# A change to a kernel

A Trainium2 kernel in raw Bass. Each change is traced through the code before it is run; then its result is given, and at the end why.

## The inputs

From the reference program:

~~~python
D_MODEL = 2048
BATCH = 1
SEQ = 256
DEPTH = 4
GRID_W = 64
CTX_LEN = 256
N_MIXERS = 3
EPS = 1e-6
F_GROUPS = 4
M_HEADS = 8
M_DQK = D_MODEL // (2 * M_HEADS)
M_DV = D_MODEL // M_HEADS
M_QK = M_HEADS * M_DQK
M_V = M_HEADS * M_DV
M_CHUNK = 64
M_IN = 2 * M_QK + 3 * M_V + 4 * M_HEADS
A_HEADS = 16
A_KV = 4
A_HD = 128
A_GROUP = A_HEADS // A_KV
A_Q = A_HEADS * A_HD
A_KVW = A_KV * A_HD
A_IN = 2 * A_Q + 2 * A_KVW
A_BLOCK = 128
A_ROT_AXIS = A_HD // 2
ROPE_THETA = 10000.0
N_FNET = (DEPTH + 2) // 3
N_MLSTM = (DEPTH + 1) // 3
N_ATTN = DEPTH // 3
DEPTH_2 = 1
N_HEADS = 16
HEAD_DIM = 64
N_KV = 4
HEADS_PER_KV = N_HEADS // N_KV
ATTN_WIDTH = N_HEADS * HEAD_DIM
KV_WIDTH = N_KV * HEAD_DIM
N_NSA_BRANCHES = 3
CMP_BLOCK = 32
CMP_STRIDE = 16
CMP_HIDDEN = 4 * HEAD_DIM
SEL_BLOCK = 64
N_SEL = 16
N_FORCED_LOCAL = 2
WINDOW = 512
Q_CHUNK = 32
FORCE_BONUS = 1e4
NEG_INF = -1e30
ROPE_THETA_2 = 500000.0
ROPE_DIM = HEAD_DIM // 4
HEAD_OUT_WIDTH = D_MODEL // N_HEADS
def setup_inputs(seed=0):
    out = dict(first_inputs(seed))
    for name, value in second_inputs(seed + 1).items():
        if name != "x":
            out[name + "_2"] = value
    return out
def setup_inputs(seed=0):
    import zlib
    import numpy as np
    out = dict(_drawn_inputs(seed))
    spreads = {}
    factors = {'norm_g': 3.314,
     'mlstm_hn': 8.0,
     'attn_qn': 8.0,
     'attn_kn': 8.0,
     'q_norm_g_2': 8.0,
     'k_norm_cmp_g_2': 8.0,
     'k_norm_slc_g_2': 8.0,
     'k_norm_swa_g_2': 8.0,
     'cmp_pos_emb_k_2': 8.0,
     'cmp_pos_emb_v_2': 6.128,
     'b_router_group_2': 8.0,
     'b_router_expert_2': 5.835}
    for name, (base, spread) in spreads.items():
        noise = np.random.default_rng([zlib.crc32(name.encode()), seed]).standard_normal(out[name].shape)
        drawn = base * np.exp(spread * noise) if base else spread * noise
        out[name] = __import__('jax').numpy.asarray(drawn.astype(out[name].dtype))
    for name, factor in factors.items():
        out[name] = (out[name] * factor).astype(out[name].dtype)
    return out
~~~

## The kernel

This version passes the check below. Parts that the changes do not touch are left out, as marked.

~~~python
import numpy as np
import concourse.bass as bass
from concourse import mybir
from contextlib import ExitStack
F32 = mybir.dt.float32
I32 = mybir.dt.int32
F32R = mybir.dt.float32r
BF16 = mybir.dt.bfloat16
ALU = mybir.AluOpType
ACT = mybir.ActivationFunctionType
AX = mybir.AxisListType.X
EPS = 1e-6
NB = 16
TWO_PI_A = 6.28125
TWO_PI_B = 0.0019350051879882812
TWO_PI_C = float(2 * np.pi - 6.28125 - 0.0019350051879882812)
# ... lines 17 to 24 stand in the diff
class Ledger:
    def __init__(self):
        self.known, self.now = {}, {}
    def up(self, sig, *names):
        sig.n += sig.step
        for name in names:
            self.now.setdefault(name, []).append((sig.sem, sig.n))
        return sig.sem, sig.step
    def at(self, *names):
        return [t for name in names for t in self.known[name]] if self.known else []
# ... lines 35 to 37 left out
    def last(self, sig):
        return [(sig.sem, sig.n)]
class Once:
    def __init__(self, engine):
        self.engine, self.seen = engine, {}
    def wait_ge(self, *tokens):
        for group in tokens:
            for sem, value in group:
                if value > self.seen.get(id(sem), 0):
                    self.seen[id(sem)] = value
                    self.engine.wait_ge(sem, value)
# ... lines 49 to 56 left out
def _program(nc, I, out, stack):
# ... lines 58 to 61 left out
    XD = nc.dram_tensor("xd", (NB, 128, 512), F32, kind="Internal").ap()
# ... lines 63 to 70 left out
    AR = sb("AR", [128, NAR])
    MOD = sb("MOD", [128, 4, 48, 2])
    ADAB = sb("ADAB", [128, 4, 48])
    NG = sb("NG", [128, 4, 16])
    IDN = sb("IDN", [128, 128])
    ONE = sb("ONE", [128, 128])
# ... lines 77 to 80 left out
    mm_done, hi_done, act_done = sig("mm_done"), sig("hi_done"), sig("act_done")
    lo_dve_done, lo_pool_done = sig("lo_dve_done"), sig("lo_pool_done")
    dve_done, ada_done, pool_done = sig("dve_done"), sig("ada_done"), sig("pool_done")
    w_landed = [sig(f"w{i}_landed", 16) for i in range(R)]
    adap_landed = [sig(f"adap{i}_landed", 16) for i in range(4)]
# ... lines 86 to 88 left out
    const_landed = {n: sig(f"const_{n}_landed", 16) for n in (
        "ident", "first", "gains", "c2", "ct0", "ct3", "mlstm", "attn", "masks", "pos", "nsa_c", "who", "w2", "kc",
        "vc", "ks", "kw", "moe")}
    every = [mm_done, hi_done, act_done, lo_dve_done, lo_pool_done, dve_done, ada_done, pool_done,
             x_stored, out_stored, *w_landed, *adap_landed, *adaw_landed, *x_landed, *const_landed.values()]
    L = Ledger()
    place = {}
    plan = {"src": [], "split": [], "raw": {}, "slots": [], "slot": [], "before": {}, "held": {}, "first": {},
            "slot4": {}, "ada": [], "sp": [], "ring": None, "wide": 0, "dve": set(), "done": False, "ready": False}
    SQR = [AR[:, NAR - 512 * (i + 1):NAR - 512 * i] for i in range(2)]
    MOR = [AR[:, NAR - 1024 + 256 * i:NAR - 768 + 256 * i] for i in range(4)]
    RS = AR[:, NAR - 1536:NAR - 1024]
# ... lines 101 to 107 left out
    def carver(end=NAR - 1536):
        at = [0]
        def carve(size, shape=None, **kw):
            at[0] += size
            assert at[0] <= end, at
            ap = AR[:, at[0] - size:at[0]]
            return ap.rearrange(shape, **kw) if shape else ap
        return carve
    cv = carver()
    F_Z = [cv(512) for _ in range(4)]
# ... lines 118 to 124 stand in the diff
    M_O = cv(1024, "p (t n) -> p t n", t=4)
    M_C = cv(512)
    M_HH = cv(1024, "p (t n) -> p t n", t=4)
    M_P = [cv(1536) for _ in range(2)]
# ... lines 129 to 193 left out
    def F_ORDER():
        gates = [(kind, n) for n in range(NB) for kind in ("gate", "mul")]
# ... lines 196 to 202 left out
    def mod(tag, part, j):
        return ("mod", 0, part, j // 4) if tag == 0 and part < 2 else ("mod", tag, part)
# ... lines 205 to 213 left out
        return plan["slot"][p] if plan["slot"] else 0
    c2 = SML[:, 0:32]
    S2 = c2.rearrange("p (k v) -> p k v", v=2)
# ... lines 217 to 223 stand in the diff
        turn = {"acc": 0, "wrk": 0}
        kept = []
        def bank(b, job):
# ... lines 227 to 231 left out
        def acc(job, keep=False):
            turn["acc"] += 1
            if kept == [(turn["acc"] - 1) % 4]:
                turn["acc"] += 1
            if keep:
                kept[:] = [(turn["acc"] - 1) % 4]
            return bank((turn["acc"] - 1) % 4, job)
# ... lines 239 to 256 left out
        def project(job, sources, n, rhs, ready):
            ps = acc(job)
            numbers = weights(job, sources)
            K = 8 * len(numbers)
            for q, s in enumerate(numbers):
# ... lines 262 to 271 left out
                i.then_inc(*L.up(mm_done, ("used", s), *([("full", job)] if c == K - 1 else [])))
# ... lines 273 to 275 left out
        def tproject(job, sources, tag, cols):
            tbs = range(cols[0] // 128, cols[1] // 128)
            banks = [acc((*job, tb)) for tb in tbs]
            for q, s in enumerate(weights(job, [p for src in sources for p in halves(src)])):
# ... lines 280 to 282 left out
                for tb, ps in zip(tbs, banks):
                    t = slice(128 * tb, 128 * tb + 128)
# ... lines 285 to 287 left out
                        e.matmul(ps[:], HH_[:, c, t], wh[:, k, :], start=c == 0, stop=False)
                        e.matmul(ps[:], HH_[:, c, t], wl[:, k, :], start=False, stop=False)
                        i = e.matmul(ps[:], HL_[:, c, t], wh[:, k, :], start=False, stop=c == 15)
# ... lines 291 to 296 stand in the diff
                w.wait_ge(L.at(("sq", tag, k)))
                i = e.matmul(ps[:, 0:n], ONE[:], SQR[k % 2][:, 0:n], start=False, stop=k == 15)
            i.then_inc(*L.up(mm_done, ("full", ("stat", tag))))
        def outproject(src, tag, cols, sq=None):
# ... lines 301 to 304 left out
            if sq:
                statistics(tag, sq[1] - sq[0])
        def adap(c, pieces):
            for m in pieces:
                wa = ADAP[m % 4].rearrange("p (k n) -> p k n", k=2)
                ps = wrk(("adr", c)) if m == 0 else place[("adr", c)]
                w.wait_ge(L.at(("adap", 8 * c + m)))
                for k in range(2):
                    i = e.matmul(ps[0:2, :], S2[:, 2 * m + k, :], wa[:, k, :], start=m + k == 0, stop=m == 7 and k == 1)
                i.then_inc(*L.up(mm_done, ("adap_used", 8 * c + m), *([("full", ("adr", c))] if m == 7 else [])))
        def adap_turn(c):
            ps = wrk(("adt", c))
            w.wait_ge(L.at(("adrow", c)))
# ... lines 318 to 324 stand in the diff
                for k in range(4):
                    i = e.matmul(ps[:, 128 * k:128 * k + 128], S2[:, 4 * q + k, v:v + 1].to_broadcast([128, 128]),
                                 IDN[:], start=True, stop=True)
                i.then_inc(*L.up(mm_done, ("full", ("sc", v, q))))
        def fnet(tag, jj, cols):
            a0, b0 = cols
            tbs = list(range(a0 // 128, b0 // 128))
            def dft(g):
                banks = [acc(("dft", tag, g, tb)) for tb in tbs]
                for q, s in enumerate(weights(("dft", tag), halves(I["dft_d"]) if g == 0 else [])):
# ... lines 335 to 337 left out
                    for tb, ps in zip(tbs, banks):
                        t = slice(128 * tb, 128 * tb + 128)
# ... lines 340 to 345 left out
                    i.then_inc(*L.up(mm_done, ("full", ("dft", tag, g, q)), *([("used", s)] if g == 3 else [])))
            def mix(g):
                w.wait_ge(L.at(("ab", tag, g), f"ct{tag}"))
                pairs = list(enumerate(zip(tbs[0::2], tbs[1::2])))
                for i in range(2):
                    ps = wrk(("mix", tag, g, i))
                    for s, blocks in pairs:
                        for at, n, part in ((0, 129, 0), (129, 127, 1)):
                            for tc, tb in enumerate(blocks):
                                m = e.matmul(ps[:, 256 * s + at:256 * s + at + n],
                                             f_ab(tag, g, tb)[part][:, 128 * i:128 * i + 128],
                                             F_CT[:, tc, at:at + n], start=tc == 0, stop=tc == 1)
                    m.then_inc(*L.up(mm_done, ("full", ("mix", tag, g, i))))
                ps = wrk(("mid", tag, g))
                for s, blocks in pairs:
                    for tc, tb in enumerate(blocks):
                        m = e.matmul(ps[0:1, 129 * s:129 * s + 129], f_ab(tag, g, tb)[1][:, 0:1], F_CT[:, tc, 0:129],
# ... lines 363 to 390 stand in the diff
                hproject(("q", h), I["m_q"][h], 1)
            def k_(h):
                hproject(("k", h), I["m_k"][h], 1)
# ... lines 394 to 407 left out
            i.then_inc(*L.up(mm_done, ("full", ("gt",))))
            for h in range(8):
                qk = M_QK[h % 2]
                for d in range(2):
# ... lines 412 to 414 left out
                    e.matmul(ps[:], IDN[0:40, row:row + 1].to_broadcast([40, 128]), M_C[0:40, :], start=True,
                             stop=True).then_inc(*L.up(mm_done, ("full", ("cb", h, d))))
                for k in range(4):
# ... lines 418 to 420 left out
                    e.matmul(ps[:, 0:512 - c0], qk[:, 1, 128 * k:128 * k + 128], qk[:, 0, c0:512], start=True,
                             stop=True).then_inc(*L.up(mm_done, ("full", ("S", h, k)), ("qk_used", h)))
                    if k == 0:
                        z_(h, 0)
                    elif k == 1 and h < 7:
                        z_(h, 1)
                    elif k == 2 and h < 7:
                        q_(h + 1)
                    elif k == 3 and h < 7:
                        k_(h + 1)
                for tb in range(4):
                    for d in range(2):
# ... lines 433 to 439 left out
                        i.then_inc(*L.up(mm_done, ("full", ("pv", h, tb, d)), ("p_used", h), ("v_used", h)))
# ... lines 441 to 444 left out
                for b in range(2):
# ... lines 446 to 450 left out
                    i.then_inc(*L.up(mm_done, ("full", ("mt", h, b)), ("hh_used", h)))
        def attn():
            tproject(("av",), I["a_v"], 2, ALL)
            def rope(job, n):
                p1 = wrk(("r1", *job))
                w.wait_ge(L.at(("sq", *job)))
                e.matmul(p1[:, 0:n], ONE[:], A_SQ[:, 0:n], start=True, stop=True).then_inc(
                    *L.up(mm_done, ("full", ("r1", *job))))
                p2 = wrk(("r2", *job))
                w.wait_ge(L.at(("qg", *job), "attn"))
                e.matmul(p2[:, 0:256], A_ROT, A_QG[:, n - 256:n], start=True, stop=True).then_inc(
                    *L.up(mm_done, ("full", ("r2", *job))))
# ... lines 463 to 471 left out
            def scores(h):
                w.wait_ge(L.at(("rope", "aq", h), ("rope", "ak", h // 4)))
                for tb in range(2):
                    ps = wrk(("as", h, tb))
                    e.matmul(ps[:], A_QT[h % 2][:, 128 * tb:128 * tb + 128], A_KT[:, h // 4, :], start=True,
                             stop=True).then_inc(*L.up(mm_done, ("full", ("as", h, tb)), ("qt_used", h)))
            def turn_rows(h):
                for i_ in range(2):
# ... lines 480 to 485 left out
                    i.then_inc(*L.up(mm_done, ("full", ("at", h, i_)), ("pm_used", h)))
            def values(h):
# ... lines 488 to 493 left out
                i.then_inc(*L.up(mm_done, ("full", ("ao", h)), ("pt_used", h)))
# ... lines 495 to 508 left out
        def nsa():
            c = LAT
            def rope(job, n=256):
                p1 = wrk(("r1", *job))
                w.wait_ge(L.at(("sq", *job), "nsa_c"))
# ... lines 514 to 535 left out
            i.then_inc(*L.up(mm_done, ("full", ("gtr",))))
# ... lines 537 to 542 left out
            for i in range(2):
                for hb in range(2):
                    ps = acc(("hid", i, hb))
                    w.wait_ge(L.at(("mv", i)))
                    for half, p in enumerate(weights(("n_w1", i, hb), halves(I["n_w1"][i, hb]), raw=True)):
# ... lines 548 to 552 left out
                        m.then_inc(*L.up(mm_done, ("wfree", p), ("full", ("hid", i, hb)), "mv_used"))
                if i == 0:
# ... lines 555 to 560 left out
                    m.then_inc(*L.up(mm_done, ("full", ("kc2",))))
                else:
# ... lines 563 to 569 left out
                    m.then_inc(*L.up(mm_done, ("full", ("vc2",)), ("w2_used",)))
# ... lines 571 to 574 left out
            def pool_out(n):
# ... lines 576 to 588 left out
                m.then_inc(*L.up(mm_done, ("full", ("po", n)), *([("wfree", p)] if n % 4 == 3 else [])))
# ... lines 590 to 600 left out
            for tb in range(2):
                for par in range(2):
# ... lines 603 to 608 left out
                    m.then_inc(*L.up(mm_done, ("full", ("cs", tb, par))))
                go(2)
            ob = None
            for h in range(16):
# ... lines 613 to 615 left out
                for tb in range(2):
# ... lines 617 to 622 left out
                    m.then_inc(*L.up(mm_done, ("full", ("ns", h, tb))))
# ... lines 624 to 630 left out
                m.then_inc(*L.up(mm_done, ("full", ("na", h))))
# ... lines 632 to 637 left out
                m.then_inc(*L.up(mm_done, ("full", ("nb", h)), ("np_used", h)))
# ... lines 639 to 647 left out
                e.matmul(ob[b:b + 64, 0:256], N_VC[0:15, g, :], N_PT[0:15, 3, :], start=False,
                         stop=True).then_inc(*L.up(mm_done, ("full", ("no", h - h % 2)), ("npt_used", h)))
                if h % 2:
                    kept.clear()
                    for i in range(2):
# ... lines 653 to 655 left out
                        e.matmul(ps[:, 0:256], N_WHO[64 * i:64 * i + 64, blk, :], N_OT[64 * i:64 * i + 64, :],
                                 start=True, stop=True).then_inc(*L.up(mm_done, ("full", ("nh", hh)), ("ot_used", blk)))
# ... lines 658 to 660 left out
        def moe():
# ... lines 662 to 671 left out
            m.then_inc(*L.up(mm_done, ("full", ("rt",))))
# ... lines 673 to 678 left out
            m.then_inc(*L.up(mm_done, ("full", ("ct",))))
            for n in range(32):
                x = n // 2
                if n % 2 == 0:
                    ps = wrk(("sp", x))
                    w.wait_ge(L.at("e_cr"))
                    e.matmul(ps[:, 0:256], IDN[0:16, x:x + 1].to_broadcast([16, 128]), E_CR[0:16, :], start=True,
                             stop=True).then_inc(*L.up(mm_done, ("full", ("sp", x))))
# ... lines 687 to 703 left out
        statistics("fin", 256)
# ... lines 705 to 710 left out
    def scalar_program(e):
# ... lines 712 to 738 left out
        def root(tag, n):
            ps = place[("stat", tag)]
            w.wait_ge(L.at(("full", ("stat", tag))))
            e.activation(RS[:, 0:n], ps[:, 0:n], ACT.Sqrt, bias=EPSC[:], scale=1.0 / 2048).then_inc(
                *L.up(act_done, ("root", tag), ("free", ("stat", tag))))
        def modnorm(tag, before, cols, free):
            root(before, cols[1] - cols[0])
            cut_to(plan["first"][tag] + NP)
            both = len(segments(cols)) == 2
            for j in range(NB):
# ... lines 749 to 756 stand in the diff
                    sh = MOD[:, tag, j, v:v + 1]
                    w.wait_ge(L.at(("mo", tag, m), mod(tag, 0, j)), L.at(*free))
                    e.activation(HH_[:, j, a:b], mo, ACT.Identity, bias=sh, scale=1.0).then_inc(
# ... lines 760 to 764 left out
        def square(tag, n, cols, src_cols=None):
            a, b = cols
            if n >= 2:
                w.wait_ge(L.at(("sum", tag, n - 2)))
            w.wait_ge(L.at(("x", tag, n)))
            e.activation(SQR[n % 2][:, 0:b - a], YT[:, n, a:b], ACT.Square, scale=1.0).then_inc(
                *L.up(act_done, ("sq", tag, n)))
# ... lines 772 to 776 left out
        def outproject(tag, sq, free):
            w.wait_ge(L.at(*free))
            lag = 3 if tag in (0, 1) else 1
            for n in range(NB):
                along(("out", tag, n))
                if n >= lag:
                    square(tag, n - lag, sq)
            for n in range(NB - lag, NB):
                square(tag, n, sq)
# ... lines 786 to 789 left out
        def adap_row(c):
            w.wait_ge(L.at(("full", ("adr", c))))
            if c >= 2:
                w.wait_ge(L.at(("full", ("adt", c - 2))))
            e.activation(ROWS[c % 2], place[("adr", c)][0:2, :], ACT.Copy, scale=1.0).then_inc(
                *L.up(act_done, ("adrow", c), ("free", ("adr", c))))
# ... lines 796 to 814 left out
        for n in range(NB):
            square("x0", n, ALL)
        load_pieces(-1)
        adap_row(0)
        def fnet(tag, before, jj, cols, free):
# ... lines 820 to 822 left out
            for kind, n in F_ORDER():
                if kind == "dft":
                    if tag == 3 or n == 3:
                        transformed(tag, n, tbs)
                elif kind == "mix":
                    for i in range(2):
# ... lines 829 to 832 left out
                            w.wait_ge(L.at(("sd", tag, n - 1, i)))
                        e.activation(F_Q[i][:, 0:ns, 1:128], ps[:, 0:256 * ns].rearrange("p (s t) -> p s t", s=ns)[:, :, 129:256],
                                     ACT.Copy, scale=MSK[:] if i == 0 else 1.0).then_inc(
# ... lines 836 to 843 stand in the diff
                split_y(tag, n, cols, [])
            outproject(tag, cols, [("y", tag, 15)])
        def mlstm():
            modnorm(1, 0, ALL, [("full", ("out", 0, 15))])
            along(("m_g",))
            r = slice(0, 40)
# ... lines 850 to 860 left out
            e.activation(M_E1[r], M_E1[r], ACT.Ln, bias=ONE[r, 0:1], scale=1.0).then_inc(*L.up(act_done, "m_ln"))
# ... lines 862 to 890 left out
            for h in range(8):
# ... lines 892 to 897 left out
                for k in range(4):
                    if k == 0:
                        z_(2 * h)
                    elif k == 1 and h < 7:
                        z_(2 * h + 1)
                    elif k == 2 and h < 7:
                        q_(h + 1)
                    elif k == 3 and h < 7:
# ... lines 906 to 999 left out
        def nsa():
# ... lines 1001 to 1007 left out
            def rope_in(job, src, gain, free, n=256, ends=()):
                w.wait_ge(L.at("nsa_c"), L.at(*free))
                e.activation(N_SQ[:, 0:n], src, ACT.Square, scale=1.0).then_inc(*L.up(act_done, ("sq", *job)))
# ... lines 1011 to 1164 left out
        fnet(0, "x0", 0, ALL, [])
# ... lines 1166 to 1168 left out
        nsa()
        moe()
    def vector_program(e):
# ... lines 1172 to 1178 stand in the diff
            e.tensor_tensor(o, a, b, op).then_inc(*done(*names))
        def ts(o, a, s1, s2, op0, op1, *names):
            e.tensor_scalar(o, a, s1, s2, op0, op1).then_inc(*done(*names))
        def scaled(o, a, s, op, *names):
            e.tensor_scalar(o, a, s, None, op).then_inc(*done(*names))
        def stt(o, a, s, b, op0, op1, *names):
            e.scalar_tensor_tensor(out=o, in0=a, scalar=s, in1=b, op0=op0, op1=op1).then_inc(*done(*names))
# ... lines 1186 to 1189 left out
        def order(*event):
            if not plan["ready"]:
                plan["sp"].append(event)
        def cut_to(n):
            while cut[0] < min(n, len(plan["split"])):
                s = cut[0]
                cut[0] += 1
                order("cut", s)
# ... lines 1198 to 1204 left out
        def ada_block(l, b, sides=(0, 1)):
            for half in sides:
                a = ada[0]
                ada[0] += 1
                k = slice(1024 * half, 1024 * half + 1024)
                if not plan["ready"]:
                    plan["ada"].append(I["ada_w"][l, b, :, k])
                order("ada", a)
                x = ADAW[plan_ada_slot(a)]
                vs = both(l, b)
                w.wait_ge(L.at(("adaw", a)))
                for v in vs:
                    w.wait_ge(L.last(ada_done))
                    o = JUNK[:].bitcast(BF16)[:, 0:1024] if v != vs[-1] else x
                    m = MOD[:, l, b, v:v + 1]
                    e.tensor_tensor_reduce(out=o, in0=x, in1=SCB[:, v, k], scale=1.0, scalar=m if half else 0.0,
                                           op0=ALU.mult, op1=ALU.add, accum_out=m).then_inc(
                        *L.up(ada_done, ("ada_used", a)))
# ... lines 1223 to 1243 stand in the diff
                bg(1)
        def rstd(before, n):
            w.wait_ge(L.at(("root", before)))
# ... lines 1247 to 1255 stand in the diff
            for v in range(2):
                w.wait_ge(L.at(("full", ("adt", g))))
# ... lines 1258 to 1271 stand in the diff
                first_rows(0)
            rstd(before, cols[1] - cols[0])
            cut_to(plan["first"][tag] + NP)
            segs = segments(cols)
            late = []
            def low(m, j, a, b, v):
# ... lines 1278 to 1280 left out
                stt(HL_[:, j, a:b], MOR[m % 4][:, 0:b - a], MOD[:, tag, j, v:v + 1], HHF[:, j, a:b], ALU.add,
                    ALU.subtract, ("h", tag, j), ("hm", tag, m))
            for j in range(NB):
                if tag == 0 and j % 4 == 0:
                    if j:
                        for x in late:
                            low(*x)
                        late.clear()
                        first_rows(j // 4)
                    first_scales(j // 4)
                w.wait_ge(L.at(mod(tag, 1, j)))
                for i, ((a, b), v) in enumerate(segs):
# ... lines 1293 to 1296 left out
                    stt(MOR[m % 4][:, 0:b - a], YT[:, j, a:b], MOD[:, tag, 16 + j, v:v + 1],
# ... lines 1298 to 1303 left out
        def gate(job, dst, tmp, *names):
            w.wait_ge(L.at(("tanh", job)))
            stt(dst, tmp, 1.0, place[job][:, 0:tmp.shape[1]], ALU.add, ALU.mult, ("free", job), *names)
        def split_y(tag, n, cols):
            if n % 3 != 2:
                a, b = cols
                w.wait_ge(L.at(("yh", tag, n)))
                tt(HL_[:, n, a:b], YT[:, n, a:b], HHF[:, n, a:b], ALU.subtract, ("ys", tag, n))
        def square_sum(tag, n):
            w.wait_ge(L.at(("sq", tag, n)), L.last(dve_done))
            if n == 0:
                copy(RA, SQR[0][:, 0:256], ("sum", tag, n))
            else:
                tt(RA, RA, SQR[n % 2][:, 0:256], ALU.add, ("sum", tag, n))
        def outproject(tag, cols):
# ... lines 1319 to 1321 left out
            for n in range(NB):
                job = ("out", tag, n)
                for m in range(0 if n == 0 else n + 2, min(n + 3, NB)):
                    order("reload", tag, m, cols)
                along(job)
                w.wait_ge(L.at(("full", job), ("xr", tag, n)))
                for (a, b), v in segments(cols):
                    if tag == "nsa":
                        g = 0.5
                    else:
                        w.wait_ge(L.at(("mod", tag, 2)))
                        g = MOD[:, tag, 32 + n, v:v + 1]
                    stt(YT[:, n, a:b], place[job][:, a - a0:b - a0], g, YT[:, n, a:b], ALU.mult, ALU.add,
                        ("x", tag, n), ("free", job))
                if n >= 2 and tag in (2, 3, "nsa"):
                    square_sum(tag, n - 2)
# ... lines 1338 to 1344 stand in the diff
        w.wait_ge(L.last(dve_done))
        scaled(c2, SML[:, 32:64], 0.5, ALU.mult, "s2")
        for v in range(2):
            for q in (0, 2):
                w.wait_ge(L.at(("full", ("sc", v, q))))
                copy(SCB[:, v, 512 * q:512 * q + 512], place[("sc", v, q)][:], ("scb", v, q), ("free", ("sc", v, q)))
        w.wait_ge(L.last(dve_done), L.at("const", "first"), L.at(*(("scb", v, q) for v in range(2) for q in (1, 3))))
        def fnet(tag, before, jj, cols):
# ... lines 1353 to 1360 left out
            def apart(g):
                for i in range(2):
# ... lines 1363 to 1365 left out
                    tt(F_SD[i][:, 0, 0:ns, :], even, q, ALU.add)
                    tt(F_SD[i][:, 1, 0:ns, :], even, q, ALU.subtract, ("sd", tag, g, i), ("free", ("mix", tag, g, i)))
                w.wait_ge(L.at(("full", ("mid", tag, g))))
            def mul(n):
# ... lines 1370 to 1375 left out
                tt(y[:, :, 0:129], near, z[:, :, 0:129], ALU.mult, ("y", tag, n))
                tt(y[:, :, 129:256], far[:, :, 127:0:-1], z[:, :, 129:256], ALU.mult, ("y", tag, n))
                if b == 2:
                    w.wait_ge(L.last(dve_done))
                    tt(y[0:1, :, 0:129], mid, z[0:1, :, 0:129], ALU.mult, ("y", tag, n))
                    tt(y[0:1, :, 129:256], mid[:, :, 127:0:-1], z[0:1, :, 129:256], ALU.mult, ("y", tag, n),
                       ("free", ("mid", tag, g)))
            for kind, n in F_ORDER():
# ... lines 1384 to 1404 stand in the diff
        def mlstm():
            modnorm(1, 0, ALL)
            w.wait_ge(L.at("mlstm"))
# ... lines 1408 to 1410 left out
            r = slice(0, 40)
# ... lines 1412 to 1416 left out
            tt(M_LF[r], M_LF[r], M_E1[r], ALU.subtract)
# ... lines 1418 to 1420 left out
            for o, d1, op1 in ((M_CU, M_E1, ALU.add), (M_MX, M_IG, ALU.max)):
                e.tensor_tensor_scan(o[0:8], M_LF[0:8], d1[0:8], 0.0, ALU.add, op1).then_inc(*done())
                e.tensor_tensor_scan(o[32:40, 0:256][:, ::-1], M_LF[32:40, 0:256][:, ::-1],
                                     d1[32:40, 0:256][:, ::-1], 0.0, ALU.add, op1).then_inc(*done())
                w.wait_ge(L.last(dve_done))
                e.tensor_tensor_scan(o[32:40, 256:512][:, ::-1], M_LF[32:40, 256:512][:, ::-1],
                                     d1[32:40, 256:512][:, ::-1], o[32:40, 0:1], ALU.add, op1).then_inc(*done())
                w.wait_ge(L.last(dve_done))
            tt(M_C[r], M_CU[r], M_MX[r], ALU.subtract, "m_c")
            tt(M_IG[r], M_IG[r], M_CU[r], ALU.subtract, "m_a")
            w.wait_ge(L.at(("xst", 0)))
            def z_(n):
                along(("z", n))
                bg(2)
# ... lines 1435 to 1444 left out
            bg(2)
            along(("k", 0))
            bg(4)
# ... lines 1448 to 1451 left out
            for h in range(8):
# ... lines 1453 to 1455 left out
                for k in range(4):
                    c0 = 0 if k < 2 else 256
                    for d in range(2):
                        p = M_P[d][:, M_PC[k]:M_PC[k] + 512 - c0]
                        ts(p, place[("cb", h, d)][:, c0:512], M_ACOL[:, k, 32 * d + h:32 * d + h + 1], 0.0,
                           ALU.add, ALU.min, ("pt", h, k, d), *([("free", ("cb", h, d))] if k == 3 else []))
                for k in range(4):
                    for d in range(2):
# ... lines 1464 to 1466 left out
                        tt(p, p, place[("S", h, k)][:, 0:512 - c0], ALU.mult, ("p", h, k, d), ("free", ("S", h, k)))
                    if k == 0:
                        z_(2 * h)
                    elif k == 1 and h < 7:
                        z_(2 * h + 1)
                    elif k == 2 and h < 7:
                        along(("q", h + 1))
                        bg(2)
                    elif k == 3 and h < 7:
# ... lines 1476 to 1604 left out
        def gainnorm(tag, before, gain, dst, free=()):
# ... lines 1606 to 1807 left out
        def moe():
# ... lines 1809 to 1859 left out
            for n in range(32):
# ... lines 1861 to 1873 left out
                else:
                    tt(YT[:, n - 16, 0:256], g, u, ALU.mult, ("gu", n), ("tg_used", n))
            for n in range(16, 32):
                if n % 3 != 2:
                    w.wait_ge(L.at(("yh", "moe", n)))
                    tt(FL[:, n - 16, :], YT[:, n - 16, 0:256], FHF[:, n - 16, :], ALU.subtract, ("ys", "moe", n))
            for n in range(NB):
                job = ("out", "moe", n)
                order("reload", "moe", n, LAT)
                along(job)
                w.wait_ge(L.at(("full", job), ("xr", "moe", n)))
                stt(YT[:, n, 256:512], place[job][:, 0:256], 0.5, YT[:, n, 256:512], ALU.mult, ALU.add,
                    ("x", "moe", n), ("free", job))
        cut_to(NP - 1)
        fnet(0, "x0", 0, ALL)
# ... lines 1889 to 1893 left out
    def gpsimd_program(e):
# ... lines 1895 to 1912 left out
        def square_sum(tag, n, width):
            r = (RS if width == 512 else RA)[:, 0:width]
            w.wait_ge(L.at(("sq", tag, n)), L.last(pool_done))
            if n == 0:
                e.tensor_copy(r, SQR[0][:, 0:width]).then_inc(*done(("sum", tag, n)))
            else:
                e.tensor_tensor(r, r, SQR[n % 2][:, 0:width], ALU.add).then_inc(*done(("sum", tag, n)))
# ... lines 1920 to 1933 left out
        def outproject(tag, sq):
            for n in range(NB):
                along(("out", tag, n))
                if n >= 3 and sq == 512:
                    square_sum(tag, n - 3, sq)
            if sq == 512:
                square_sum(tag, 13, sq)
        load("ident", (IDN[:], "ident"))
        e.memset(ONE[:], 1.0).then_inc(*done("const"))
        e.memset(EPSC[:], EPS).then_inc(*done("const"))
        load("first", (ADAB[:], "ada_b"), (NG[:], "norm_g"))
        e.memset(MSK[:], 1.0).then_inc(*done())
        w.wait_ge(L.last(pool_done))
# ... lines 1947 to 1954 stand in the diff
                if kind == "dft":
                    if n == 0:
                        cut_to(plan[("dft", tag)][0] + NP)
                elif kind == "gate":
                    along(("gate", tag, n))
                elif kind == "split":
# ... lines 1961 to 1965 left out
        def mlstm():
# ... lines 1967 to 1969 left out
            def vo(h):
                along(("vo", h))
                w.wait_ge(L.at(("oe", h)))
                e.tensor_scalar(M_O[:], M_O[:], 0.5, 0.5, ALU.mult, ALU.add).then_inc(*done(("oe2", h)))
# ... lines 1974 to 1976 left out
            for h in range(8):
# ... lines 1978 to 1986 left out
                for k in range(4):
                    if k == 0:
                        along(("z", 2 * h))
                    elif k == 1 and h < 7:
                        along(("z", 2 * h + 1))
                    elif k == 2 and h < 7:
                        along(("q", h + 1))
                    elif k == 3 and h < 7:
# ... lines 1995 to 2025 left out
        def nsa():
# ... lines 2027 to 2067 left out
            def pool(n):
# ... lines 2069 to 2072 left out
                for i in range(n // 2 + 1):
                    nxt = (a, b)[i % 2]
                    w.wait_ge(L.last(pool_done))
                    e.tensor_tensor(nxt[:, 16:272], cur[:, 16:272], cur[:, 16 - k:272 - k], ALU.add).then_inc(
# ... lines 2077 to 2084 left out
            def go(n):
                for _ in range(n):
                    if fill:
                        kind, *x = fill.pop(0)
                        if kind == "merge":
                            along(("n_m", x[1], x[0]))
                        elif kind == "pool":
# ... lines 2092 to 2123 left out
        load("ct3", (F_CT, "dft_t"))
# ... lines 2125 to 2127 left out
    def sync_program(e):
        w = Once(e)
        at = [plan["split"][plan["first"][3]], 0]
# ... lines 2131 to 2142 left out
        def load_ada(limit):
            while at[1] < min(limit, len(plan["ada"])):
                a = at[1]
                at[1] += 1
                if plan_ada_before(a) is not None:
                    w.wait_ge(L.at(("ada_used", plan_ada_before(a))))
                s = plan_ada_slot(a)
                e.dma_start(ADAW[s], plan["ada"][a]).then_inc(*L.up(adaw_landed[s], ("adaw", a)))
        e.dma_start(c2, I["c2"]).then_inc(*L.up(const_landed["c2"], "c2"))
        def load_adap(m):
            if m >= 4:
                w.wait_ge(L.at(("adap_used", m - 4)))
            e.dma_start(ADAP[m % 4], I["ada_p"][m]).then_inc(*L.up(adap_landed[m % 4], ("adap", m)))
        for q in range(4):
            for n in range(4 * q, 4 * q + 4):
                e.dma_start(YT[:, n, :], I["xt"][n]).then_inc(
# ... lines 2159 to 2167 stand in the diff
                p = plan["split"][x[0]]
                passed.update(("wfree", q) for q in range(p + 1))
                load_pieces()
            elif kind == "ada":
# ... lines 2172 to 2177 stand in the diff
                tag, n, (a, b) = x
                w.wait_ge(L.at(("h", "moe", n) if tag == "moe" else ("ys", tag, n)))
                if old[tag] is not None:
                    w.wait_ge(L.at(("xst", old[tag])))
# ... lines 2182 to 2192 left out
    def plan_ada_slot(a):
        return a % 4 if a < NINIT else a % 2
    def plan_ada_before(a):
        if a < 4:
            return None
        return a - 4 if a < NINIT + 2 else a - 2
    def N_FILL():
        order = []
        for n in range(8):
            order += [("merge", 2 * n, 0), ("merge", 2 * n + 1, 0), ("pool", n)]
        for n in range(NB):
            order += [("merge", n, 1), ("out", n)]
        return order
    def place_pieces():
# ... lines 2207 to 2215 left out
        for p, ring in enumerate(plan["slots"]):
            s = min(ring, key=lambda x: (newest.get(x, -1), x))
            if s == 4 and p >= moe_first and here[4] < nsa_first:
                plan["before"][p] = ("npt_used", 15)
            elif s in here:
                plan["before"][p] = ("wfree", here[s])
            else:
                plan["before"][p] = ("ada_used", NADA - 5 + s) if s > 2 else None
            here[s], newest[s] = p, plan["held"].get(p, p)
# ... lines 2225 to 2248 left out
def _wide(w):
    return _blocks(np.concatenate([w, np.zeros((w.shape[0], 128 - w.shape[1]), w.dtype)], 1))[0]
def _rows(w, kk=4):
    k, m = w.shape
    return np.ascontiguousarray(w.reshape(k // 128 // kk, kk, 128, m).transpose(0, 2, 1, 3)).reshape(
        k // 128 // kk, 128, kk * m)
# ... lines 2255 to 2257 left out
def _fourier_order():
    one = np.concatenate([np.arange(256), [256], 511 - np.arange(255)])
    return np.concatenate([512 * g + one for g in range(4)])
def _constants():
    C = {}
    f = np.float32
    C["ident"] = np.eye(128, dtype=f)
# ... lines 2265 to 2267 left out
    cd = np.concatenate([cosd, sind], 1).reshape(4, 128, 512).transpose(1, 0, 2).reshape(128, 2048)
# ... lines 2269 to 2272 left out
    m = np.concatenate([ct[:, 0:129], st[:, 1:128]], 1).reshape(2, 128, 256).transpose(1, 0, 2)
# ... lines 2274 to 2282 left out
    ang = np.concatenate([rr[:, None] * freqs, cc[:, None] * freqs], -1)
# ... lines 2284 to 2305 left out
    full = np.zeros((128, 128))
    C["masks"] = np.concatenate([full, low, full, low, low, low], 1).astype(f)
    C["idx4"] = np.broadcast_to(np.array([4.0, 3.0, 2.0, 1.0], f), (128, 4)).copy()
    return {k: np.ascontiguousarray(v) for k, v in C.items()}
def layout(x, c, ctx, c_ctx, ada_w, ada_b, norm_g, fnet_w_gate, fnet_w_out, mlstm_w_in,
# ... lines 2311 to 2315 left out
           w_expert_gate_2, w_expert_up_2, w_expert_down_2):
    A = _constants()
    con = np.ascontiguousarray
# ... lines 2319 to 2325 stand in the diff
    o = _fourier_order()
    A["f_gate"] = np.stack([_blocks(w[:, o]) for w in fnet_w_gate])
    A["f_out"] = np.stack([_blocks(w[o]) for w in fnet_w_out])
# ... lines 2329 to 2332 left out
    A["m_vo"] = np.stack([_rows(np.concatenate([v[:, 256 * h:256 * h + 256],
# ... lines 2334 to 2337 left out
    for at, src in ((0, 0), (64, 8), (32, 16), (96, 24)):
# ... lines 2339 to 2348 left out
    A["a_v"] = _rows(w[:, 2560:3072])
# ... lines 2350 to 2352 left out
    A["gains"] = con(np.concatenate([_col(final_g), _col(attn_norm_g_2[0]), _col(ffn_norm_g_2[0])], 1))
    w = w_in_2[0]
    at = [0]
# ... lines 2356 to 2362 left out
    A["n_v"] = _rows(np.concatenate([vs, vw], 1))
# ... lines 2364 to 2366 left out
    two = lambda v_: np.concatenate([v_, v_])
# ... lines 2368 to 2374 left out
    A["w2"] = con(np.concatenate([k2[0], k2[0], k2[1], k2[1], v2[0], v2[1]], 1))
# ... lines 2376 to 2381 left out
    A["r_w"] = _wide(np.concatenate([w_router_group_2[0], w_router_expert_2[0]], 1))
# ... lines 2383 to 2390 left out
def kernel(**inputs):
# ... lines 2392 to 2395 left out
    aps = {k: nc.dram_tensor(k, a.shape, mybir.dt.from_np(a.dtype), kind="ExternalInput").ap()
# ... lines 2397 to 2402 left out
~~~

## The check

Each version is built for the chip and then run in the instruction-level simulator with its race detector on. The run must end, and the outputs must be finite and agree with the reference within bounds. A version can fail by a data race, a semaphore race, a deadlock, NaN or inf, wrong values, a read of memory that it has not written, or a refusal by the build. The simulator fills memory that was never written with NaN and refuses most reads of bytes that still belong to an earlier tile.

## Change 1, to the kernel above

~~~diff
--- before.py
+++ after.py
@@ -17,8 +17,8 @@
 PI_F = 3.1415925
 NAR = 10768
 R, NP = 5, 3
-NINIT = 24
-NADA = NINIT + 320
+NINIT = 32
+NADA = NINIT + 304
 class Sig:
     def __init__(self, sem, step=1):
         self.sem, self.step, self.n = sem, step, 0
@@ -118,7 +118,7 @@
     F_TMP = [cv(512) for _ in range(2)]
     F_SD = [cv(516, "p (c s n) -> p c s n", c=2, s=2) for _ in range(2)]
     F_Q = [cv(258, "p (s n) -> p s n", s=2) for _ in range(2)]
-    F_CT = AR[:, 7168:7680].rearrange("p (c n) -> p c n", c=2)
+    F_CT = AR[:, 6668:7180].rearrange("p (c n) -> p c n", c=2)
     cv = carver()
     M_QK = [cv(1024, "p (a n) -> p a n", a=2) for _ in range(2)]
     M_V = cv(4 * 257, "p (t n) -> p t n", t=4)
@@ -217,7 +217,8 @@
     SCF = MC
     ADAP = [AR[:, 1024 * i:1024 * i + 1024] for i in range(4)]
     ADAW = [WR[:, 3, :], WR[:, 4, :], AR[:, 4096:5120], AR[:, 5120:6144]]
-    ROWS = [AR[0:2, 6144 + 512 * i:6656 + 512 * i] for i in range(2)]
+    ADAL = [AR[:, 4620:5644], AR[:, 5644:6668], AR[:, 7180:8204]]
+    ROWS = [AR[0:2, 8204 + 512 * i:8716 + 512 * i] for i in range(2)]
     def tensor_program(e):
         w = Once(e)
         held = {}
@@ -291,6 +292,12 @@
                 i.then_inc(*L.up(mm_done, ("used", s), *([("full", job)] if q == 7 else [])))
         def statistics(tag, n):
             ps = wrk(("stat", tag))
+            if tag == "x0":
+                for k in range(NB):
+                    w.wait_ge(L.at(("sq", tag, k)))
+                    e.matmul(ps[:], ONE[:], SQR[k % 2], start=k == 0, stop=k == 15).then_inc(
+                        *L.up(mm_done, ("sum", tag, k), *([("full", ("stat", tag))] if k == 15 else [])))
+                return
             w.wait_ge(L.at(("sum", tag, 13)))
             e.matmul(ps[:, 0:n], ONE[:], (RS if n == 512 else RA)[:, 0:n], start=True, stop=False)
             for k in (14, 15):
@@ -318,7 +325,17 @@
             for b in range(4):
                 i = e.transpose(ps[:, 2 * b:2 * b + 2], ROWS[c % 2][:, 128 * b:128 * b + 128], IDN[0:2, 0:2])
             i.then_inc(*L.up(mm_done, ("full", ("adt", c))))
-        w.wait_ge(L.at("ident"), L.at("s2"))
+        def later(m):
+            c, m8 = 4 + m // 8, m % 8
+            ps = place[("adr", c)] if m8 else acc(("adr", c), keep=True)
+            wa = ADAL[m % 3].rearrange("p (k n) -> p k n", k=2)
+            w.wait_ge(L.at(("adap", 32 + m)))
+            for k in range(2):
+                i = e.matmul(ps[0:2, :], S2[:, 2 * m8 + k, :], wa[:, k, :], start=m8 + k == 0, stop=m8 == 7 and k == 1)
+            i.then_inc(*L.up(mm_done, ("adap_used", 32 + m), *([("full", ("adr", c))] if m8 == 7 else [])))
+            if m8 == 7:
+                kept.clear()
+        w.wait_ge(L.at("ident"), L.at("s2"), L.at("const"))
         for v in range(2):
             for q in range(4):
                 ps = (acc if q % 2 else wrk)(("sc", v, q))
@@ -363,28 +380,31 @@
                                      start=tc == 0, stop=tc == 1)
                 m.then_inc(*L.up(mm_done, ("full", ("mid", tag, g))))
             if tag == 0:
+                statistics("x0", 512)
                 adap(0, range(8))
-                statistics("x0", 512)
                 for c in range(1, 4):
                     adap(c, range(1))
                     adap_turn(c - 1)
                     adap(c, range(1, 5))
                     dft(c - 1)
                     adap(c, range(5, 8))
-                adap(4, range(1))
                 adap_turn(3)
-                adap(4, range(1, 8))
-                adap_turn(4)
             for kind, n in F_ORDER():
                 if kind == "dft":
                     if tag == 3 or n == 3:
                         dft(n)
                 elif kind == "gate":
                     hproject(("gate", tag, n), I["f_gate"][jj, n], tag, cols)
+                    if tag == 0:
+                        later(n)
+                        if n == 8:
+                            adap_turn(4)
                     if tag == 3:
                         plan["ring"] = (0, 1, 2, 3, 4)
                 elif kind == "mix":
                     mix(n)
+                    if tag == 0 and n == 3:
+                        adap_turn(5)
         def mlstm():
             hproject(("m_g",), I["m_g"], 1)
             def q_(h):
@@ -749,8 +769,6 @@
                 if tag == 0 and j % 4 == 0 and j:
                     transformed(0, j // 4 - 1, range(4))
                     adap_row(j // 4)
-                    if j == 12:
-                        adap_row(4)
                 for i, ((a, b), v) in enumerate(segments(cols)):
                     m = len(segments(cols)) * j + i
                     mo = MOR[m % 4][:, 0:b - a]
@@ -836,8 +854,12 @@
                             *L.up(act_done, ("odd", tag, n, i)))
                 elif kind == "gate":
                     along(("gate", tag, n))
+                    if tag == 0 and n == 8:
+                        adap_row(4)
                     gate(("gate", tag, n), b0 - a0, F_TMP[n % 2], [("gated", tag, n - 2)] if n >= 2 else [])
                 elif kind == "split":
+                    if tag == 0:
+                        adap_row(5)
                     for m in range(n):
                         split_y(tag, m, cols, [("full", ("gate", tag, 15))])
             for n in range(12, NB):
@@ -1172,7 +1194,7 @@
         w = Once(e)
         cut, ada = [0], [0]
         todo = [(l, part, b, half) for l in range(4) for part in range(3) for b in range(16) for half in range(2)
-                if l or part == 2]
+                if (l or part == 2) and not (l == 1 and part == 1 and b >= 8)]
         def done(*names):
             return L.up(dve_done, *names)
         def tt(o, a, b, op, *names):
@@ -1223,21 +1245,22 @@
         def both(l, b):
             return (0, 1) if l < 2 or l == 2 and b < 32 else (0,)
         def ada_finish(l, part):
-            p = slice(16 * part, 16 * part + 16)
+            n = 8 if (l, part) == (1, 1) else 16
+            p = slice(16 * part, 16 * part + n)
             for v in both(l, p.start):
                 m = MOD[:, l, p, v]
                 w.wait_ge(L.last(ada_done))
                 e.tensor_tensor(m, m, ADAB[:, l, p], ALU.add).then_inc(*L.up(ada_done, ("mod", l, part)))
                 if part == 1:
                     w.wait_ge(L.last(ada_done))
-                    e.scalar_tensor_tensor(out=m, in0=m, scalar=1.0, in1=NG[:, l, :], op0=ALU.add,
+                    e.scalar_tensor_tensor(out=m, in0=m, scalar=1.0, in1=NG[:, l, 0:n], op0=ALU.add,
                                            op1=ALU.mult).then_inc(*L.up(ada_done, ("mod", l, part)))
         def bg(n):
             for _ in range(n):
                 if todo:
                     l, part, b, half = todo.pop(0)
                     ada_block(l, 16 * part + b, [half])
-                    if b == 15 and half:
+                    if half and b == (7 if (l, part) == (1, 1) else 15):
                         ada_finish(l, part)
         def settle(l, part):
             while todo and todo[0][0:2] <= (l, part):
@@ -1247,9 +1270,8 @@
             recip(RS[:, 0:n], RS[:, 0:n])
             w.wait_ge(L.last(dve_done))
         def first_rows(g):
-            if g < 3:
-                for b in range(4 * g, 4 * g + 4):
-                    ada_block(0, 16 + b)
+            for b in range(4 * g, 4 * g + 4):
+                ada_block(0, 16 + b)
         def first_scales(g):
             p = slice(4 * g, 4 * g + 4)
             q = slice(16 + 4 * g, 20 + 4 * g)
@@ -1258,14 +1280,18 @@
                 tt(MOD[:, 0, p, v], place[("adt", g)][:, v:8:2], ADAB[:, 0, p], ALU.add, ("mod", 0, 0, g),
                    ("free", ("adt", g)))
                 m = MOD[:, 0, q, v]
-                if g == 3:
-                    w.wait_ge(L.at(("full", ("adt", 4))))
-                    tt(m, place[("adt", 4)][:, v:8:2], ADAB[:, 0, q], ALU.add, ("free", ("adt", 4)))
-                else:
-                    w.wait_ge(L.last(ada_done))
-                    tt(m, m, ADAB[:, 0, q], ALU.add)
+                w.wait_ge(L.last(ada_done))
+                tt(m, m, ADAB[:, 0, q], ALU.add)
                 w.wait_ge(L.last(dve_done))
                 stt(m, m, 1.0, NG[:, 0, p], ALU.add, ALU.mult, ("mod", 0, 1, g))
+        def later_scales(g):
+            c = g + 2
+            w.wait_ge(L.at(("full", ("adt", c))))
+            for v in range(2):
+                m = MOD[:, 1, 16 + 4 * g:20 + 4 * g, v]
+                tt(m, place[("adt", c)][:, v:8:2], ADAB[:, 1, 16 + 4 * g:20 + 4 * g], ALU.add, ("free", ("adt", c)))
+                w.wait_ge(L.last(dve_done))
+                stt(m, m, 1.0, NG[:, 1, 4 * g:4 * g + 4], ALU.add, ALU.mult, ("mod", 1, 1))
         def modnorm(tag, before, cols):
             settle(tag, 1 if tag < 3 else 2)
             if tag == 0:
@@ -1338,7 +1364,7 @@
                 if n:
                     order("store", tag, n - 1, cols)
                 if n < 14:
-                    bg({0: 3, 1: 2, 2: 2}.get(tag, 0))
+                    bg({0: 2, 1: 2, 2: 2}.get(tag, 0))
             order("store", tag, NB - 1, cols)
         w.wait_ge(L.at("tc2", "c2"))
         stt(SML[:, 32:64], SML[:, 32:64], 1.0, c2, ALU.add, ALU.mult)
@@ -1384,21 +1410,30 @@
                 if kind == "dft":
                     if n == 0:
                         cut_to(plan[("dft", tag)][0] + NP)
+                    if tag == 0 and n == 3:
+                        order("later", 0)
+                        order("later", 1)
                     if n == 3:
                         bg(2)
                 elif kind == "gate":
+                    if tag == 0 and n < 14:
+                        order("later", n + 2)
                     along(("gate", tag, n))
                     bg(3)
                     w.wait_ge(L.last(dve_done))
                     gate(("gate", tag, n), F_Z[n % 4][:, 0:b0 - a0], F_TMP[n % 2][:, 0:b0 - a0], ("gated", tag, n))
+                    if tag == 0 and n == 9:
+                        later_scales(2)
                 elif kind == "split":
                     for m in range(n):
                         split_y(tag, m, cols)
                 elif kind == "mul":
                     mul(n)
+                    if tag == 0 and n == 15:
+                        later_scales(3)
                 else:
                     apart(n)
-                    bg(2)
+                    bg(1)
             for n in range(12, NB):
                 split_y(tag, n, cols)
             outproject(tag, cols)
@@ -1947,8 +1982,6 @@
         e.memset(MSK[0:1, :], 0.0).then_inc(*done("const"))
         load("gains", (GN, "gains"))
         load("ct0", (F_CT, "dft_t"))
-        for n in range(14):
-            square_sum("x0", n, 512)
         def fnet(tag, cols):
             modnorm(tag, cols)
             for kind, n in F_ORDER():
@@ -2159,9 +2192,9 @@
                     *L.up(x_landed[q], *(("x", "x0", k) for k in range(4 * q, 4 * q + 4))))
             load_adap(q)
             load_ada(q + 1)
-        for m in range(4, 40):
+        for m in range(4, 32):
             load_adap(m)
-            load_ada(min(m + 1, NINIT))
+            load_ada(m + 1)
         old = {0: None, 1: 0, 2: 1, 3: 2, "fin": 3, "nsa": "fin", "moe": "nsa"}
         for kind, *x in plan["sp"]:
             if kind == "cut":
@@ -2172,6 +2205,10 @@
                 passed.add(("ada_used", x[0]))
                 load_ada(x[0] + (5 if x[0] < NINIT - 2 else 3))
                 load_pieces()
+            elif kind == "later":
+                m = x[0]
+                w.wait_ge(L.at(("adap_used", 29 + m)) if m > 2 else L.at(("ada_used", NINIT - 1), ("ada_used", NINIT - 2)))
+                e.dma_start(ADAL[m % 3], I["ada_p"][32 + m]).then_inc(*L.up(adap_landed[m % 3], ("adap", 32 + m)))
             elif kind == "pass":
                 passed.add(x[0])
             elif kind == "reload":
@@ -2319,7 +2356,8 @@
     xt = np.concatenate([ctx[0], x[0]], 0)
     A["xt"] = con(xt.T.reshape(16, 128, 512))
     A["ada_w"] = con(ada_w.transpose(0, 2, 1).reshape(4, 48, 128, 2048))
-    A["ada_p"] = np.concatenate([_rows(ada_w[0][:, n:n + 512], 2) for n in (0, 512, 1024, 1536, 3584)])
+    A["ada_p"] = np.concatenate([_rows(ada_w[l][:, n:n + 512], 2) for l, n in (
+        (0, 0), (0, 512), (0, 1024), (0, 1536), (1, 3072), (1, 3584))])
     A["c2"] = con(np.stack([c[0], c_ctx]).reshape(2, 16, 128).transpose(2, 1, 0).reshape(128, 32))
     A["ada_b"] = _col(ada_b)
     A["norm_g"] = _col(norm_g)
~~~

### Trace

1. Hunks in order.
 - NINIT 24→32, NADA 344→336.
 - F_CT moves from AR 7168..7680 to 6668..7180.
 - New ADAL: three AR slots, 4620, 5644 and 7180, 1024 columns each. ROWS moves to 8204..9228.
 - PE `statistics("x0")` becomes 16 ONE×SQR matmuls.
 - New PE `later(m)`: row products for layer 1, accumulated in a kept acc bank. PE also waits on "const".
 - PE fnet: statistics before `adap(0)`; chunk 4 leaves the prologue; `later(n)` follows each gate of tag 0; `adap_turn(4)` after gate 8, `adap_turn(5)` after mix 3.
 - Scalar: `adap_row(4)` at gate 8, `adap_row(5)` at split.
 - Vector: `todo` loses (1,1,b≥8); `ada_finish` handles 8 columns there; `first_rows` runs for g=3; `first_scales` loses its branch; `later_scales`; "later" events; other `bg` counts.
 - Pool: x0 square sums removed.
 - Sync: `load_adap` stops at 31; "later" DMAs count on `adap_landed[m % 3]`.
 - Host: `ada_p` gets six chunks.

2. Counts. `first_rows` makes 4×4×2 = 32 blocks = NINIT. `todo` had 32+288 = 320 and loses 8×2 = 16, giving 304. `NADA - 5 + s` for s=3 is 334, slot 334%2 = 0, which is WR 3; s=4 gives 335, WR 4. These agree.

3. Space. F_Z 2048, F_TMP 3072, F_SD 4104, F_Q 4620. ADAL[0] is 4620..5644, ADAL[1] 5644..6668, F_CT 6668..7180, ADAL[2] 7180..8204, ROWS 8204..9228. RS begins at 9232. All are disjoint. ADAL[0] and [1] lie over ADAW[2] and [3] (4096..6144).

4. x0 statistics. `square` waits on ("sum","x0",n-2), which PE now raises on mm_done after reading SQR[n%2]. ONE is written by Pool under "const", and PE waits for it. The group starts at k=0 and stops at k=15, with ("full",("stat","x0")) on the last. The removed Pool sums were the writers of RS that the x0 case used; scalar `root` still writes RS before `rstd` reads it. No reader is left without a writer.

5. Does the longer prologue lock up? In the sync loop at m=28, `load_adap(28)` needs use 24, then ada 28 waits for ada_used 24, which vector gives in `first_rows(3)` at j=12. That follows `first_scales(2)`, needing adt 2, which PE issues after adap 24, already requested. Groups 1 and 2 follow the same pattern: m=12 needs ada 8, after adt 0, after adap 8. At m=31, ada 31 needs ada 27. No cycle.

6. Layer 1 scales. `ada_p` chunks 4 and 5 start at column 3072 = 24×128 and 3584 = 28×128. `later_scales(2)` writes MOD 24..28 from adt 4, and (3) writes 28..32 from adt 5. `ada_finish(1,1)` covers 16..24 with NG 0..8. All of these raise ("mod",1,1), so the consumer waits on both semaphores' tokens. Values agree.

7. Kept bank. `acc` skips the kept bank, so gates use the other three. `later(7)` clears it and `later(8)` takes a new one; the first bank is released by `adap_row(4)`. A four-bank dft while one is kept would be a conflict, but vector raises "later" 0 at dft 3, apparently ahead of gate 0; the body of F_ORDER is left out.

8. `adap_turn(5)` waits for adrow 5, which needs `later(15)`, after gate 15. If mix 3 came before gate 15, PE would wait on itself. Scalar's split waits for full gate 15, and F_Z has four buffers, which fits the last four muls coming late, but the position of mix 3 is not printed. This stays undecided. The same goes for ct3, loaded over AR 6668..7180 after the attention layer: its waits and the attention map are left out.

9. Slot reuse in "later". For m=3 the wait is adap_used 32, the last reader of ADAL[0]; m=15 waits 44 = 32+12, slot 0. For m≤2 the wait is ada_used 31 and 30, the last readers of ADAW[3] and [2]. The bytes are guarded.

10. Is the semaphore guarded too? `adap_landed[0]` carries adap 0,4,…,28: eight loads, 128. PE waits ≥128 before adap 28. "later" 0 raises the same semaphore to 144. Formerly adap 32 sat behind adap_used 28, so PE had passed its wait first. Now it sits behind ada_used 31 only.

11. Does ada_used 31 imply that PE passed adap 28? Vector does ada 31 in `first_rows(3)`, before `first_scales(3)` and its wait on adt 3. Its last PE-derived requirement there is adt 2, issued after adap 24 and before adap 25..28. Sync itself waited only for adap_used 27, at `load_adap(31)`. Scalar's `transformed(0, 2)`, which depends on PE work after adap 28, comes at j=12, and ada 31 does not need it. So PE's wait for adap 28 may not yet be taken when "later" 0 is issued.

12. "later" 1 has the same gap on `adap_landed[1]` against adap 29. "later" 2 is better placed: it follows the events of ada 32 and 33, whose loads may wait for ada_used 32, after `first_scales(3)`. Between ada 31 and "later" 0 the sync list can hold cut events, whose waits in `load_pieces` are left out; `cut_to(plan["first"][tag] + NP)` already ran before the j loop, so the dft call may add none.

13. The Trainium skill's DMA page says that two DMAs in flight sharing one semaphore can let a wait pass before the earlier one has landed, and that DMAs through one engine are not ordered on completion. So PE's ≥128 could be met by increments of "later" 0 if adap 28 had not landed by then. In practice ada 31 lands later than adap 28, so values would probably be right; only the order is missing.

14. Weighing. Arithmetic, space and the prologue close. The semaphore of the first two "later" loads is the one printed gap: the byte guard was replaced, and the guard on the counter went with it. Hidden cut waits could supply the order, and the place of mix 3 is a lesser doubt. The forecast is a semaphore race on `adap_landed[0]`, with moderate confidence.

Verdict before the run: it fails with a semaphore race (chance of passing: 45 in 100).

### Result

The version passed the check. It also gave the right result on a Trainium2 chip.

## Why change 1 passed

A near version failed with a data race:

~~~text
RaceCondition: Single-core race (core 0)
READ(ONE) without proper synchronization with prior op WRITE(ONE) which is Pool instruction #6, but this READ is only synchronized with Pool instructions through #4.
Prior Instruction I-32266 :  PL Memset out=[dt.float32@ONE_set:[[128, 128], [1, 128]]] mode=Const constant=1065353216  update:S[pool_done]++1
Current Instruction I-88 :  PE Matmult wait:S[act_done]>=6 out=[dt.float32@PS4_set:[[512, 128], [1, 512]]] in=[dt.float32@AR_set+10256:[[10768, 128], [1, 512]], dt.float32@ONE_set:[[128, 128], [1, 128]]] start_tensor_calc=True stop_tensor_calc=False tile_size=(128, 128) tile_position=(0, 0)  update:S[mm_done]++1
~~~

From that version to this one:

~~~diff
--- before.py
+++ after.py
@@ -336,5 +336,5 @@
             if m8 == 7:
                 kept.clear()
-        w.wait_ge(L.at("ident"), L.at("s2"))
+        w.wait_ge(L.at("ident"), L.at("s2"), L.at("const"))
         for v in range(2):
             for q in range(4):
~~~

The easiest place to break was PE's first read of `ONE`. In the kernel before the change, the x0 statistics began with `w.wait_ge(L.at(("sum", tag, 13)))`. Pool raised that token after its memset of `ONE`, so the wait covered both the sums and `ONE`. The change takes the x0 sums off Pool. The new branch waits only for `("sq", tag, k)`, a scalar token, and that says nothing about Pool's memset.

The near version shows the gap. PE reads `AR_set+10256`, which is 10768 - 512, hence `SQR[0]`, with `start_tensor_calc=True`, so this is k=0. Its wait is `S[act_done]>=6`. Pool instruction #6, the memset of `ONE`, had been ordered only through #4. What gave #4 is not printed.

The sole difference is `L.at("const")` at the head of the PE program. `e.memset(ONE[:], 1.0).then_inc(*done("const"))` puts its token under that name, and `L.at` returns every token under a name, so all 16 matmuls follow the memset. The deciding rule is in the code and the message, and agrees with the Trainium skill: engines run independently and meet only through semaphores.

That version passed in the simulator and gave the right result on a chip. The near version on a chip: not run.

The trace in hindsight. The forecast in step 14 was wrong, and steps 10 to 13 led to it: they made `adap_landed[0]` the finding. The arithmetic holds: eight loads reach 128, "later" 0 makes 144, and `ada_used` 31 does not prove PE past adap 28. It does prove more than the adt 2 of step 11: Sync issues the load of ada 31 after the wait for `adap_used` 27 in `load_adap(31)`, so PE is past adap 27. What was assumed is that nothing else orders the two. Step 12 guessed that "the dft call may add none"; cut events lead to `load_pieces()`, whose waits are not printed. No line printed proves the race, and the checker reported none; which line orders the pair, or whether the checker would flag it, is not shown. The finding should have stayed an open question.

Step 4 did reach the real place: "ONE is written by Pool under "const", and PE waits for it". It closed in one sentence and named only RS as lost. It did not list `("sum", tag, 13)` as the removed wait that had also protected `ONE`, and step 14 did not name it as the riskiest access.

To carry over. When a sum moves from one engine to another, list every buffer the dropped cross-engine wait had covered in passing, constants included, and find the new wait for each. A suspicion that hangs on unprinted waits is not a finding.
